# A change to a kernel

A Trainium2 kernel in raw Bass. Each change is traced through the code before it is run; then its result is given, and at the end why.

## The inputs

From the reference program:

~~~python
D_MODEL = 1024
BATCH = 1
SEQ = 1024
DEPTH = 2
DEC_BATCH = 1
DEC_SEQ = 64
PAST_LEN = 256
CHUNK = 64
QBLOCK = 128
ROPE_THETA = 500000.0
EPS = 1e-6
HEAD_DIM = 64
ROT_DIM = HEAD_DIM // 4
A_HEADS = 8
A_KV_HEADS = 2
IDX_HEADS = 8
IDX_DIM = 32
IDX_ROT = IDX_DIM // 4
TOPK_MAX = 256
B_HEADS = 8
Q_RANK = 256
KV_RANK = 128
B_NOPE = 64
B_ROPE = 32
B_VDIM = 64
C_HEADS = 8
D_HEADS = 8
D_FF = 2816
CONV_W = 3
N_EVEN = (DEPTH + 1) // 2
N_ODD = DEPTH // 2
EVEN_SPLIT = [A_HEADS * HEAD_DIM, A_KV_HEADS * HEAD_DIM, A_KV_HEADS * HEAD_DIM,
              IDX_HEADS * IDX_DIM, IDX_DIM, IDX_HEADS, Q_RANK, KV_RANK, B_ROPE]
ODD_SPLIT = [C_HEADS * HEAD_DIM] * 3 + [C_HEADS] + [D_HEADS * HEAD_DIM] * 3
EVEN_IN = sum(EVEN_SPLIT)
ODD_IN = sum(ODD_SPLIT)
EVEN_MIX = A_HEADS * HEAD_DIM + B_HEADS * B_VDIM
ODD_MIX = (C_HEADS + D_HEADS) * HEAD_DIM
kernel_name = 'hybrid_dsa_mla_fox_stickbreak_convffn_step'
~~~

The reference program's inputs, by name, type and shape:

~~~text
x_prompt: float32 [1, 1024, 1024]
x_sample: float32 [1, 64, 1024]
cache_a_k: float32 [1, 1, 256, 2, 64]
cache_a_v: float32 [1, 1, 256, 2, 64]
cache_a_idx_k: float32 [1, 1, 256, 32]
cache_b_latent: float32 [1, 1, 256, 128]
cache_b_rope: float32 [1, 1, 256, 32]
cache_c_k: float32 [1, 1, 256, 8, 64]
cache_c_v: float32 [1, 1, 256, 8, 64]
cache_c_logf: float32 [1, 1, 256, 8]
cache_d_k: float32 [1, 1, 256, 8, 64]
cache_d_v: float32 [1, 1, 256, 8, 64]
state_ffn_conv: float32 [2, 1, 2, 2816]
g_mix: float32 [2, 1024]
g_ffn: float32 [2, 1024]
g_final: float32 [1024]
w_in_even: float32 [1, 1024, 1480]
g_b_q: float32 [1, 256]
g_b_kv: float32 [1, 128]
w_b_uq: float32 [1, 256, 768]
w_b_ukv: float32 [1, 128, 1024]
w_o_even: float32 [1, 1024, 1024]
w_in_odd: float32 [1, 1024, 3080]
b_forget: float32 [1, 8]
w_o_odd: float32 [1, 1024, 1024]
w_up: float32 [2, 1024, 5632]
w_conv: float32 [2, 3, 2816]
b_conv: float32 [2, 2816]
w_down: float32 [2, 2816, 1024]
~~~

## The kernel

This version passes the check below. Parts that the changes do not touch are left out, as marked.

~~~python
import math
from contextlib import ExitStack
import concourse.bass as bass
from concourse import mybir
F32 = mybir.dt.float32
F32R = mybir.dt.float32r
BF16 = mybir.dt.bfloat16
ALU = mybir.AluOpType
ACT = mybir.ActivationFunctionType
AX_X = mybir.AxisListType.X
ds = bass.ds
P = 128
D = 1024
KD = D // P
SEQ, DEC, PAST = 1024, 64, 256
NT = SEQ // P
TOK = SEQ + DEC
KEYS = SEQ + PAST + DEC
OWN = SEQ + PAST
KT = NT + PAST // P + 1
EPS = 1e-6
HD = 64
A_IN, C_IN, D_IN = 1480, 1544, 1536
# ... lines 24 to 31 left out
FROM = 1
class Phase:
    free = []
    last = []
# ... lines 36 to 41 left out
        Phase.last = self.sems
        return self.ctx.__exit__(*a)
    def sb(self, name, shape, dt=F32):
        return self.ctx.enter_context(self.nc.sbuf_tensor(f"{self.name}_{name}", shape, dt))
# ... lines 46 to 49 left out
    def sem(self, name):
        self.sems.append(Phase.free.pop(0))
        return self.sems[-1]
# ... lines 53 to 76 left out
        Phase.last = []
        return self.ctx.enter_context(self.nc.Block())
    @staticmethod
    def provide(nc, ctx):
        Phase.free = [ctx.enter_context(nc.semaphore(f"stage_sem{j}")) for j in range(SEMAPHORES)]
        shared = {x: ctx.enter_context(nc.semaphore(x)) for x in SHARED}
        Phase.unset, Phase.last = Phase.free + list(shared.values()), []
# ... lines 84 to 95 left out
def key_tile(t):
    return (P * (t + 1), 0) if t < NT else (PAST + DEC, SEQ)
# ... lines 98 to 123 left out
        self.tp = [ph.ps("ht0"), ph.ps("ht1")]
# ... lines 125 to 184 left out
FAR = KD - 1
def twin(nc, ctx, name, shape, side="left"):
    raw = ctx.enter_context(nc.sbuf_tensor(name, shape, F32, side=side))
    at = nc.sbuf_top if side == "right" else nc.sbuf_base - 4 * math.prod(shape[1:])
# ... lines 189 to 192 left out
        self.soon = [k for k in range(FAR) if k not in late]
# ... lines 194 to 216 left out
def projection(nc, dram, consts, kind, x_src, g_dram, w_dram, dst, out, pre=None):
# ... lines 218 to 224 left out
    with Phase(nc, f"proj_{kind}") as ph:
        sb, sem = ph.sb, ph.sem
# ... lines 227 to 232 left out
        staged, hhi1 = ph.twin("hhi1", [P, KD, P])
        hhi = [sb("hhi0", [P, KD, P], F32R), hhi1]
        hraw, hlo = zip(*[ph.twin(f"hlo{s}", [P, KD, P]) for s in range(2)])
        def parts(h, c0=0, n=P):
# ... lines 237 to 248 left out
        w_in = [sem(f"w_in{j}") for j in range(2 * ng if pre is None else 1)]
# ... lines 250 to 255 left out
        post, dve_step, passed, kept = sem("post"), sem("dve_step"), sem("passed"), sem("kept")
# ... lines 257 to 261 left out
        if even:
# ... lines 263 to 267 left out
            free, at = sb("free", [P, 2784]), [0]
# ... lines 269 to 369 left out
        def _(act):
# ... lines 371 to 383 left out
            def cache():
                for b in range(2):
                    act.wait_ge(cache_tp, FROM + b + 1)
                    c0 = SEQ + b * P
                    if even:
# ... lines 389 to 391 left out
                        s.activation(dst["krT"][64:96, c0:c0 + P], tq[b][64:96, 3 * P:4 * P], ACT.Copy).then_inc(cache_cp, 1)
                    else:
                        s.activation(dst["kT"][:, :, c0:c0 + P], tq[b][:].rearrange("p (c t) -> p c t", c=4),
                                     ACT.Copy).then_inc(cache_cp, 1)
# ... lines 396 to 407 left out
            def feature_major(i):
                n, q, kk, _ = span(i)
                act.wait_ge(tq_ready, FROM + ntq * i + 1)
                s.activation(dst["qaT" if even else "qT"][:, :, q], tq[0][:].rearrange("p (c t) -> p c t", c=4)[:, :, 0:n],
                             ACT.Copy, scale=HD ** -0.5).then_inc(tq_act, 1)
                act.wait_ge(tq_ready, FROM + ntq * i + 2)
                if even:
# ... lines 415 to 417 left out
                    s.activation(dst["krT"][64:96, kk], tq[1][64:96, 3 * P:3 * P + n], ACT.Copy).then_inc(tq_act, 1)
                else:
                    s.activation(dst["kT"][:, :, kk], tq[1][:].rearrange("p (c t) -> p c t", c=4)[:, :, 0:n],
                                 ACT.Copy).then_inc(tq_act, 1)
            def up_query(i):
                for g in range(2):
                    act.wait_ge(qb_mm, FROM + 2 * i + g + 1)
                    s.activation(qb[:, 4 * g:4 * g + 4, :].rearrange("p h d -> p (h d)"), tq[g][:, 0:384],
                                 ACT.Copy).then_inc(qb_cp, 1)
            def up_query_T(i):
                for g in range(2):
# ... lines 429 to 431 left out
                    s.activation(qbT[:, 4 * g:4 * g + 4, :], tq[g][0:96, :].rearrange("p (h t) -> p h t", h=4),
                                 ACT.Copy, scale=96 ** -0.5).then_inc(qbT_ready, 1)
# ... lines 434 to 441 left out
            for i, slot in steps(act):
# ... lines 443 to 456 left out
                act.wait_ge(kept, FROM + i)
                for g in range(ng):
                    act.wait_ge(mm_ready, FROM + ng * i + g + 1)
                    n = span(i)[0]
                    s.activation(proj[0:n, go[g]:go[g] + gw[g]], mm[g][0:n, 0:gw[g]], ACT.Copy).then_inc(half_act if is_last(i) else proj_act, 1)
# ... lines 462 to 467 left out
                if even:
# ... lines 469 to 474 left out
                    s.activation(nst[:, 2:4], nst[:, 0:2], ACT.Sqrt, bias=norm.eps[:]).then_inc(rt_done, 1)
# ... lines 476 to 479 left out
                s.activation(one(dst["v"], vt), proj[:, vs], ACT.Copy).then_inc(kept, 1)
# ... lines 481 to 486 left out
        def rope(v, dve, i, src, tab, nh, hd, off, half, cnt):
# ... lines 488 to 492 left out
            v.tensor_tensor(r[0], x1, cos, ALU.mult).then_inc(dve_rope, 1)
            v.tensor_tensor(r[1], x2, sin, ALU.mult).then_inc(dve_rope, 1)
            v.tensor_tensor(r[2], x1, sin, ALU.mult).then_inc(dve_rope, 1)
            v.tensor_tensor(r[3], x2, cos, ALU.mult).then_inc(dve_rope, 1)
            dve.wait_ge(dve_rope, FROM + cnt + 4)
            v.tensor_tensor(x1, r[0], r[1], ALU.subtract).then_inc(dve_rope, 1)
            v.tensor_tensor(x2, r[2], r[3], ALU.add).then_inc(dve_rope, 1)
# ... lines 500 to 502 left out
        def _(dve):
# ... lines 504 to 511 left out
            def scale(i, slot):
# ... lines 513 to 523 left out
            def latents(i):
# ... lines 525 to 528 left out
                v.scalar_tensor_tensor(lat, proj[:, 1320:1448], nst[:, 5:6], gkv[:], ALU.mult, ALU.mult).then_inc(dve_step, 1)
# ... lines 530 to 534 left out
            def feature_major(i):
# ... lines 536 to 538 left out
                v.tensor_scalar(dst["qiT"][:, :, q], tq[2][:, 0:2 * P].rearrange("p (c t) -> p c t", c=2)[:, :, 0:n],
                                32 ** -0.5, None, ALU.mult).then_inc(cqT_ready, 1)
# ... lines 541 to 586 left out
            for g in range(ng):
                dve.wait_ge(half_act, FROM + g + 1)
                z = proj[0:DEC, go[g]:go[g] + gw[g]]
                v.tensor_tensor(z, mm[g][DEC:P, 0:gw[g]], z, ALU.add).then_inc(proj_act, 1)
# ... lines 591 to 699 left out
ALL = [(p, t) for p in range(PAIRS) for t in range(TILES)]
SAMPLE_LAST = ([(p, t) for p in range(2) for t in range(6)] + [(p, t) for p in range(2) for t in (6, 7)] +
# ... lines 702 to 710 left out
        return sum(len(self.chunks(j)) for j in range(i + 1))
# ... lines 712 to 717 left out
TPB = 3
STEPS = 32
TWICE, SEARCH_ENDS = (16, 25), 29
def search_steps():
    at, done = {}, 0
    for i in range(len(ALL)):
        n = (2 if i in TWICE else 1) if i <= SEARCH_ENDS else 0
        at[i] = list(range(done, done + n))
        done += n
    assert done == STEPS
    return at
# ... lines 729 to 732 left out
class Groups:
    def __init__(self, order, copier, expands):
        self.of = []
        self.copied_by, self.place = [], []
        counts = {"act": 0, "dve": 0}
        self.jobs = {}
        for i, (p, t) in enumerate(order):
# ... lines 740 to 747 stand in the diff
                counts[by] += 1
                self.copied_by.append(by)
                self.place.append(counts[by])
                seq.append((len(self.place) - 1, what))
                if what[0] == "x":
# ... lines 753 to 758 left out
def attention(nc, dram, consts, kind, src, home, fetch=None, soon=None):
    ident, ident_bf = consts["ident"], consts["ident_bf"]
    stick, mla, fox, dsa = kind == "d", kind == "b", kind == "c", kind == "a"
    mask = None if dsa else consts[{"b": "mask_chunk", "c": "mask_causal", "d": "mask_strict"}[kind]]
    units = Units(SAMPLE_LAST if dsa else ALL)
    order, chunks, chunks_until = units.order, units.chunks, units.chunks_until
    n_units = len(order)
    def copier(what, x, j):
        if what == "x":
            return "dve" if j % 2 else "act"
        if mla or stick:
            return "act"
        return "act" if x == 0 else "dve"
    groups = Groups(order, copier, mla)
    with Phase(nc, f"att_{kind}", "sync") as ph:
# ... lines 774 to 781 stand in the diff
            up = sb("up", [P, n_top], mybir.dt.int32)
            counted = {"dve": sem("counted_dve"), "act": sem("counted_act")}
            settled, cand_ready = sem("settled"), sem("cand_ready")
        if mla or dsa:
            top, work, spare, told = src["top"], src["work"], src["top"]["spare"], sem("told")
            scratch = below if mla else sb("scratch", [P, 2 * SEQ], BF16)
            tie, beyond = scratch[:, 0:SEQ], scratch[:, SEQ:2 * SEQ]
        ahead = 3 if stick or mla else 2
        ring = ahead + 1
        prob = [[sb(f"prob{s}{h}", [P, SEQ]) for h in range(2)] for s in range(ring)]
        if mla or fox:
# ... lines 793 to 798 left out
        S = [ph.ps(f"s{h}", (P, SEQ)) for h in range(2)]
        TP = [ph.ps(f"tp{g}") for g in range(TPB)]
        O = ph.ps("o")
        cleared, staged = sem("cleared"), sem("staged")
# ... lines 803 to 817 left out
        def scores_of(i, h, n, c=None):
            half, c0, cw = chunks(i)[c or 0]
            w = key_tile(order[i][1])[0] if c is None else cw
            return S[h][0:n, 512 * half:512 * half + w]
        def hidden_of(t, n, w):
            if dsa:
                b0 = src["bias_at"][t]
                return src["bias"][0:n, b0:b0 + w]
            b0 = 0 if mla and t == NT else SEQ - P - (w - n)
# ... lines 827 to 858 left out
        def _(pool):
# ... lines 860 to 863 left out
            if fox:
                g.memset(src["qT"][:, :, TOK:], 0.0).then_inc(staged, 1)
# ... lines 866 to 870 left out
            for i, (p, t) in enumerate(order):
                n, w = queries(t), key_tile(t)[0]
                for h in range(2):
# ... lines 874 to 876 left out
                    g.tensor_scalar(pr, pr, rr[0:n, c:c + 1], 1.0, ALU.mult, ALU.mult).then_inc(prob_ready[h], 1)
        @block.tensor
        def _(pe):
            tt = nc.tensor
            def scores(i, c):
                p, t = order[i]
                k0 = key_tile(t)[1]
                n = P if fox else queries(t)
                half, c0, cw = chunks(i)[c]
                before = units.before_in_bank(i, half)
                if before is not None:
                    for h in range(2):
                        if stick:
                            pe.wait_ge(taken_done[h], FROM + before[1])
                        else:
# ... lines 892 to 898 stand in the diff
                for h in range(2):
                    last = tt.matmul(scores_of(i, h, n, c), asked(p, h, t, n), keys(p, h, k0 + c0, k0 + c0 + cw),
                                     start=True, stop=not fox and not masked)
                    if not fox and not masked:
                        last.then_inc(s_ready[h], 1)
                if fox:
                    for h in range(2):
                        hp = slice(h * HD, (h + 1) * HD)
                        tt.matmul(scores_of(i, h, n, c), src["fq"][hp, p, t * P:t * P + n],
                                  src["fk"][hp, p, k0 + c0:k0 + c0 + cw], start=False, stop=True).then_inc(s_ready[h], 1)
                if masked:
# ... lines 910 to 926 stand in the diff
                if x >= TPB:
                    pe.wait_ge(copied[groups.copied_by[x - TPB]], FROM + groups.place[x - TPB])
# ... lines 929 to 935 stand in the diff
                        last = tt.transpose(tp[0:r, (b % 4) * P:(b % 4) * P + n],
                                            prob[i % ring][a][0:n, b * P:b * P + r], ident[0:n, 0:n])
                last.then_inc(tp_ready, 1)
            def transposed(i, group):
                for x, (what, a, j) in groups.of[i]:
                    if what == "t" and j == group:
                        piece(i, x, what, a, j)
            def expanded(i):
                for x, (what, a, j) in groups.of[i]:
                    if what == "x":
                        piece(i, x, what, a, j)
            def products(i):
                p, t = order[i]
                n, s, w = queries(t), i % 2, key_tile(t)[0]
                if i:
                    pe.wait_ge(o_out, FROM + i)
# ... lines 952 to 958 stand in the diff
                for g in range(2):
                    for b, r in blocks(t, g):
                        for h in range(2):
# ... lines 962 to 970 stand in the diff
                for c in range(len(chunks(i))):
                    scores(i, c)
            for i in range(n_units):
                for c in range(2):
# ... lines 975 to 977 left out
                if i:
                    expanded(i)
                    products(i - 1)
            products(n_units - 1)
        def copy_piece(eng, by, x, i, what, a, j):
            act = by == "act"
            copy = (lambda o, z: nc.scalar.activation(o, z, ACT.Copy)) if act else nc.vector.tensor_copy
            eng.wait_ge(tp_ready, FROM + x + 1)
            tp = TP[x % TPB]
            if what == "x":
# ... lines 988 to 991 left out
                else:
                    b0 = 4 * (j - 6)
                    b1 = min(b0 + 4, KT - 1)
# ... lines 995 to 1009 left out
        def pieces_of(eng, by, i, kind, group=None):
            for x, (what, a, j) in groups.of[i]:
                if groups.copied_by[x] == by and what == kind and group in (None, j):
                    copy_piece(eng, by, x, i, what, a, j)
        @block.scalar
        def _(act):
            s_ = nc.scalar
            def sigmoids(i, c):
                p, t = order[i]
                n, c0, cw = queries(t), chunks(i)[c][1], chunks(i)[c][2]
                for h in range(2):
# ... lines 1021 to 1023 left out
                    s_.activation(rest[i % 2][h][0:n, c0:c0 + cw], scores_of(i, h, n, c), ACT.Sigmoid,
                                  scale=-1.0).then_inc(rest_done[h], 1)
                for h in range(2):
                    if i >= ring:
                        act.wait_ge(tp_ready, FROM + groups.transposed(i - ring))
                    s_.activation(prob[i % ring][h][0:n, c0:c0 + cw], scores_of(i, h, n, c), ACT.Sigmoid).then_inc(taken_done[h], 1)
            def output(i):
# ... lines 1031 to 1033 left out
                s_.activation(home[:, p, t * P:t * P + n], O[:, 0:n], ACT.Copy).then_inc(o_out, 1)
            def exponential(i, h):
# ... lines 1036 to 1042 left out
                s_.activation(z, z, ACT.Exp, bias=nm[0:n, c], scale=-1.0, accum_out=rs[0:n, c]).then_inc(exp_done[h], 1)
            def count_below(step):
                if step:
                    act.wait_ge(cand_ready, FROM + step)
                for j in range(BY_DVE, n_top):
                    w = work[SEARCHED[j]]
                    s_.activation(below[:, wide[j]:wide[j + 1]], w[:], ACT.Sign, bias=top["cand"][:, j:j + 1].bitcast(F32), scale=-1.0,
                                  accum_out=top["cnt"][:, j:j + 1]).then_inc(counted["act"], 1)
            if stick:
# ... lines 1052 to 1054 left out
                for i in range(n_units):
                    if i >= 2:
                        output(i - 2)
                    for c in range(2):
                        pieces_of(act, "act", i, "t", c)
                        if i + ahead < n_units and c < len(chunks(i + ahead)):
                            sigmoids(i + ahead, c)
                for i in (n_units - 2, n_units - 1):
# ... lines 1063 to 1072 stand in the diff
                first, second = ((i + 2, 0), (i + 2, 1)) if ahead == 3 else ((i + 1, 1), (i + 2, 0))
                pieces_of(act, "act", i, "t", 0)
                if first[0] < n_units:
                    exponential(*first)
                if mla and len(SEARCH_AT[i]) > 1:
                    count_below(SEARCH_AT[i][0])
                pieces_of(act, "act", i, "t", 1)
                if second[0] < n_units:
                    exponential(*second)
                if i:
                    pieces_of(act, "act", i, "x")
                if mla and SEARCH_AT[i]:
                    count_below(SEARCH_AT[i][-1])
            if not mla:
                s_.preload_act_table_set("sqrt_and_others")
        @block.vector
        def _(dve):
            v_ = nc.vector
            def peak(i, h):
# ... lines 1092 to 1104 left out
                v_.tensor_tensor_reduce(prob[s][h][0:n, 0:w], scores_of(i, h, n), hidden_of(t, n, w), -1.0, 3.0e38,
                                        ALU.add, ALU.min, nm[0:n, c]).then_inc(max_done[h], 1)
            def best_scores(r):
                dve.wait_ge(found, FROM + 2 * r)
                v_.max(best[0:DEC, :], src["work"][NT][0:DEC, :]).then_inc(found, 1)
            def without_best(r):
                w = src["work"][NT][0:DEC, :]
                dve.wait_ge(found, FROM + 2 * r + 1)
                v_.match_replace(w, best[0:DEC, :], w, GONE).then_inc(found, 1)
            def sample_mask():
                w, at = src["work"][NT][0:DEC, :], src["bias_at"][NT]
                dve.wait_ge(found, FROM + 2 * rounds)
                v_.tensor_scalar(src["bias"][0:DEC, at:at + key_tile(NT)[0]], w, -3.2e38, NEG, ALU.is_gt, ALU.mult).then_inc(found, 1)
            def over_sum(i, h):
# ... lines 1119 to 1123 left out
                v_.reciprocal(rr[0:n, c], rs[0:n, c]).then_inc(rcp_done[h], 1)
            def scan(i, h):
# ... lines 1126 to 1131 left out
                v_.tensor_tensor_scan(left[i % 2][h][0:n, SEQ - w:SEQ][:, ::-1], r, r, 1.0, ALU.mult, ALU.bypass).then_inc(scan_done[h], 1)
            def weigh(i, h):
# ... lines 1134 to 1140 left out
                v_.tensor_tensor(pr, pr, left[i % 2][h][0:n, SEQ - w + 1:SEQ + 1], ALU.mult).then_inc(prob_ready[h], 1)
            def output(i):
# ... lines 1143 to 1145 left out
                v_.tensor_copy(home[:, p, t * P:t * P + n], O[:, 0:n]).then_inc(o_out, 1)
# ... lines 1147 to 1153 left out
            def settle(step):
                for by, n in (("dve", BY_DVE), ("act", n_top - BY_DVE)):
                    dve.wait_ge(counted[by], FROM + n * (step + 1))
                v_.tensor_tensor(top["ok"][:], top["cnt"][:], top["limit"][:], ALU.is_le).then_inc(settled, 1)
                dve.wait_ge(settled, FROM + 2 * step + 1)
                if step:
                    v_.copy_predicated(top["bits"][:], top["ok"][:], top["cand"][:]).then_inc(settled, 1)
                else:
                    v_.tensor_scalar(top["bits"][:], top["ok"][:], 1.0, None, ALU.subtract).then_inc(settled, 1)
                dve.wait_ge(settled, FROM + 2 * step + 2)
                if step + 1 < STEPS:
                    v_.tensor_scalar(top["cand"][:], top["bits"][:], 1 << (30 - step), None, ALU.bitwise_xor).then_inc(cand_ready, 1)
# ... lines 1166 to 1171 left out
            def next_float():
                a = slice(BY_DVE, n_top)
                not_above(range(BY_DVE, n_top)).then_inc(told, 1)
                v_.tensor_scalar(up[:, a], top["bits"][:, a], 31, 1, ALU.arith_shift_right, ALU.bitwise_or).then_inc(told, 1)
                dve.wait_ge(told, FROM + 2)
                v_.tensor_tensor(top["ok"][:, a], top["cnt"][:, a], top["over"][:, a], ALU.is_le).then_inc(told, 1)
                v_.tensor_tensor(top["cand"][:, a], top["bits"][:, a], up[:, a], ALU.add).then_inc(told, 1)
                dve.wait_ge(told, FROM + 4)
                v_.copy_predicated(top["bits"][:, a], top["ok"][:, a], top["cand"][:, a]).then_inc(told, 1)
                dve.wait_ge(told, FROM + 5)
            def room_for_ties():
                not_above(range(n_top)).then_inc(told, 1)
                dve.wait_ge(told, FROM + 6)
                v_.tensor_tensor(spare[:], top["cnt"][:], top["over"][:], ALU.subtract).then_inc(told, 1)
                dve.wait_ge(told, FROM + 7)
                v_.tensor_scalar(spare[:], spare[:], TIE, None, ALU.mult).then_inc(told, 1)
                dve.wait_ge(told, FROM + 8)
            def select(t, told_before, part):
# ... lines 1190 to 1194 left out
                if part == 0:
                    dve.wait_ge(told, FROM + told_before)
                    v_.tensor_scalar(tied, w, bar, -TIE, ALU.is_equal, ALU.mult).then_inc(told, 1)
                elif part == 1:
                    v_.tensor_scalar(out, w, bar, -TIE, ALU.is_lt, ALU.mult).then_inc(told, 1)
                elif part == 2:
                    dve.wait_ge(told, FROM + told_before + 1)
                    v_.tensor_tensor_scan(left_over, tied, tied, spare[:, j:j + 1], ALU.add, ALU.bypass).then_inc(told, 1)
                elif part == 3:
                    dve.wait_ge(told, FROM + told_before + 3)
                    v_.scalar_tensor_tensor(left_over, left_over, 0.0, tied, ALU.is_lt, ALU.mult).then_inc(told, 1)
                else:
                    dve.wait_ge(told, FROM + told_before + 4)
                    v_.tensor_tensor(out, left_over, out, ALU.add).then_inc(told, 1)
            if stick:
                def remain(i):
                    for h in range(2):
                        scan(i, h)
                    for h in range(2):
                        weigh(i, h)
                for i in range(ahead - 1):
                    remain(i)
# ... lines 1217 to 1226 stand in the diff
            for h in range(2):
                over_sum(0, h)
            over_sum(1, 0)
            for i in range(n_units):
                if dsa and ROUNDS_FROM <= i < ROUNDS_FROM + rounds:
                    best_scores(i - ROUNDS_FROM)
                for c in range(2):
                    pieces_of(dve, "dve", i, "t", c)
                if i + 1 < n_units:
                    over_sum(i + 1, 1)
                if mla and len(SEARCH_AT[i]) > 1:
# ... lines 1238 to 1241 left out
                if mla and len(SEARCH_AT[i]) > 1:
                    settle(SEARCH_AT[i][0])
                if i:
                    pieces_of(dve, "dve", i, "x")
# ... lines 1246 to 1254 left out
                if mla and SEARCH_AT[i]:
                    settle(SEARCH_AT[i][-1])
                if mla and i == SEARCH_ENDS + 1:
                    next_float()
                if mla and i == SEARCH_ENDS + 2:
                    room_for_ties()
                if mla and i in CHOSEN_B:
# ... lines 1262 to 1267 left out
BY_DVE = 3
TIE = 2.0 ** 100
def search_state(sb):
    n = len(SEARCHED)
    I32 = mybir.dt.int32
# ... lines 1273 to 1278 stand in the diff
    eng.dma_start(soon["q"][p % 2][:], dram["qbT"][2 * p:2 * p + 2].rearrange("h d t -> d h t")).then_inc(soon["q_in"][p % 2], 16)
def index_scores(nc, dram, consts, src, soon):
    with Phase(nc, "index") as ph:
        sb, sem = ph.sb, ph.sem
        work = src["work"]
# ... lines 1284 to 1294 stand in the diff
        def _(sp):
            for p in range(2):
                load_up(sp, dram, soon, p)
                load_queries(sp, dram, soon, p)
        @block.tensor
        def _(pe):
            for u, (t, c0, cw, c) in enumerate(units):
                k0 = key_tile(t)[1] + c0
# ... lines 1303 to 1313 stand in the diff
            g.memset(bias[:, at[0]:at[2]], 0.0).then_inc(set_up, 1)
            pool.wait_ge(set_up, FROM + 1)
            for t in range(2):
# ... lines 1317 to 1331 stand in the diff
            v.memset(top["cand"][:].bitcast(F32), 0.0)
            for j, t in enumerate(SEARCHED):
                w = key_tile(t)[0]
                v.memset(top["over"][:, j:j + 1], float(w - TOPK_P))
                v.memset(top["limit"][:, j:j + 1], float(w - TOPK_P if j < BY_DVE else w + 1 - 2 * TOPK_P))
            for u, (t, c0, cw, c) in enumerate(units):
# ... lines 1338 to 1354 stand in the diff
def group(g):
    return slice(32 * g, 32 * g + 8)
def forget(nc, consts, dst, out):
    with Phase(nc, "forget", "sync") as ph:
        sb, sem = ph.sb, ph.sem
        fc, bf, past = dst["fc"], dst["bf"], dst["past"]
        u = sb("u", [P, KT, 8])
        e = sb("e", [P, KT, 8])
        lf = sb("lf", [P, KT, GROUPS])
        lfT = sb("lfT", [GROUPS, KEYS])
        cum = sb("cum", [GROUPS, KEYS])
        high = sb("high", [GROUPS, KEYS], F32R)
        fk, fq = sb("fk", [GROUPS, KEYS], F32R), sb("fq", [GROUPS, TILES * P], F32R)
        place = sb("place", [GROUPS, 4, P], F32R)
        tp = [ph.ps(f"tp{b}") for b in range(4)]
# ... lines 1370 to 1381 left out
        def move(eng, by, j, copy):
            what, p, c0, n = pieces[j]
            eng.wait_ge(spread, FROM + j + 1)
            copy(dst[what][:, p, c0:c0 + n], tp[j % 4][:, 0:n]).then_inc(moved[by], 1)
# ... lines 1386 to 1390 left out
        def _(sp):
            sp.wait_ge(logf_done, FROM + 1)
            sp.dma_start(out["p_c_logf"].rearrange("(t p) h -> p t h", p=P), u[:, 0:NT, :]).then_inc(stored, 16)
            sp.dma_start(out["s_c_logf"], u[0:DEC, KT - 1, :]).then_inc(stored, 16)
# ... lines 1395 to 1406 left out
        def _(dve):
            v = nc.vector
            v.tensor_tensor(u[:], fc[:], bf[:].unsqueeze(1).to_broadcast([P, KT, 8]), ALU.add).then_inc(biased, 1)
# ... lines 1410 to 1432 left out
            v.tensor_copy(lfT[:, bank(1)], tp[1][0:GROUPS, :]).then_inc(tp_out["dve"], 1)
            dve.wait_ge(tp_out["dve"], FROM + 1)
            dve.wait_ge(tp_out["act"], FROM + 1)
            for n, (c0, c1) in enumerate(((0, SEQ), (SEQ, KEYS))):
# ... lines 1437 to 1439 left out
                v.tensor_tensor_scan(cum[:, c0:c1], a, a, 0.0, ALU.add, ALU.bypass).then_inc(summed, 1)
# ... lines 1441 to 1451 left out
        def _(act):
# ... lines 1453 to 1456 left out
            s.activation(e[:], e[:], ACT.Exp, scale=-1.0).then_inc(exp_done, 1)
            act.wait_ge(exp_done, FROM + 1)
            s.activation(e[:], e[:], ACT.Ln, bias=1.0).then_inc(ln_done, 1)
            for b in (0, 2):
                act.wait_ge(tp_ready, FROM + b + 1)
                n = bank(b).stop - bank(b).start
                s.activation(lfT[:, bank(b)], tp[b][0:GROUPS, 0:n], ACT.Copy).then_inc(tp_out["act"], 1)
# ... lines 1464 to 1472 left out
        def _(pe):
# ... lines 1474 to 1485 left out
            for j, (what, p, c0, n) in enumerate(pieces):
                if j >= 4:
                    pe.wait_ge(moved["dve" if j % 2 else "act"], FROM + (j - 4) // 2 + 1)
                nc.tensor.matmul(tp[j % 4][:, 0:n], place[:, p, :], rows_of[what][:, c0:c0 + n], start=True, stop=True).then_inc(spread, 1)
def output_projection(nc, dram, consts, layer, pre, x_src, xres, mixed, hlow, nxt):
    with Phase(nc, f"out_{layer}") as ph:
        sb, sem = ph.sb, ph.sem
# ... lines 1493 to 1502 left out
        w_in, w_hi, w_lo = sem("w_in"), sem("w_hi"), sem("w_lo")
# ... lines 1504 to 1515 left out
        def _(sp):
            def load_x(i, slot):
                if is_last(i):
                    sp.dma_start(xres[0:DEC, NT, :], x_src[1]).then_inc(x_in[slot], 16)
# ... lines 1520 to 1543 left out
        def _(act):
            s = nc.scalar
            def split_w(g):
                c = slice(512 * g, 512 * g + 512)
                for k in pre.order:
                    if g == 0 and k == FAR:
                        act.wait_ge(w_in, FROM + 16)
                    elif g == 0:
                        pre.wait(act, k)
                    s.activation(whi[:, k, c], raw_of[k][:, c], ACT.Copy).then_inc(w_hi, 1)
            def high(i, slot):
# ... lines 1555 to 1557 left out
                for j in range(2):
                    s.activation(ahi[slot][:, 4 * j:4 * j + 4, 0:n], half(i, j), ACT.Copy).then_inc(a_hi, 1)
# ... lines 1560 to 1580 left out
        def _(dve):
# ... lines 1582 to 1595 left out
            def add(i, slot):
                n = span(i)[0]
                dve.wait_ge(x_in[slot], FROM + 8 * i + (8 if slot else 16))
                for g in range(2):
                    dve.wait_ge(mm_ready, FROM + 2 * i + g + 1)
                    xs = one(xres, i)[0:n, g * 512:(g + 1) * 512]
                    v.tensor_tensor(xs, mm[g][0:n, :], xs, ALU.add).then_inc(half_added if is_last(i) else added, 1)
                    if is_last(i):
                        dve.wait_ge(half_added, FROM + g + 1)
                        v.tensor_tensor(xs, mm[g][DEC:P, :], xs, ALU.add).then_inc(added, 1)
# ... lines 1606 to 1658 left out
def conv_ffn(nc, dram, consts, layer, xres, hT, first, out, x_next, fetch):
    wup, wdn = dram["w_up"][layer], dram["w_down"][layer]
    last_layer = x_next is None
    with Phase(nc, f"ffn_{layer}") as ph:
        sb, sem = ph.sb, ph.sem
# ... lines 1664 to 1682 left out
            sem("c0"), sem("c1"), sem("c2"), sem("silu"), sem("a_done"), sem("ahi_done"), sem("alo_done"))
# ... lines 1684 to 1754 left out
        def _(act):
            s = nc.scalar
            def split_up(i, c):
                for s_ in range(2):
# ... lines 1759 to 1762 left out
                    s.activation(uhi[c][:, s_], uraw[c][:, s_], ACT.Copy).then_inc(u_hi, 1)
            def split_down(i):
                act.wait_ge(draw_in, FROM + 16 * i + 16)
                s.activation(dhi[:], draw[:], ACT.Copy).then_inc(d_hi, 1)
            def chunk(i, c):
                for b in range(3):
# ... lines 1769 to 1775 left out
                    for g0, t0, w in gcols(b):
                        j = t0 - TB[b][0]
                        s.activation(G[:, g0:g0 + w], upbank(c, b, 0)[:, j:j + w], ACT.Copy).then_inc(g_out, 1)
                    act.wait_ge(g_out, FROM + 8 * i + 4 * c + (b + 1 if b < 2 else 4))
                    act.wait_ge(silu_done, FROM + m)
                    for g0, t0, w in gcols(b):
                        j = t0 - TB[b][0]
                        last = s.activation(cv[:, 0, j:j + w], G[:, g0 - 2:g0 - 2 + w], ACT.Identity,
                                            scale=ctap[:, c, 0:1], bias=ctap[:, c, 3:4])
# ... lines 1785 to 1791 left out
                    s.activation(ahi[:, c, t0:t0 + n], cv[:, 1, 0:n], ACT.Copy).then_inc(ahi_done, 1)
# ... lines 1793 to 1804 left out
            if last_layer:
                for t in range(TILES):
# ... lines 1807 to 1811 left out
                    s.activation(stat[0:n, 1, t:t + 1], stat[0:n, 0, t:t + 1], ACT.Sqrt,
                                 bias=consts["eps"][0:n]).then_inc(rt, 1)
        @block.vector
        def _(dve):
            v = nc.vector
            def final(t):
# ... lines 1818 to 1823 left out
                v.scalar_tensor_tensor(y[0:n, t % 2, :], xres[0:n, t, :], stat[0:n, 2, t:t + 1], g_final[0:n, :], ALU.mult,
                                       ALU.mult).then_inc(y_ready, 1)
            def split_up(i, c):
                for s_ in range(2):
                    dve.wait_ge(u_hi, FROM + 4 * i + 2 * c + s_ + 1)
# ... lines 1829 to 1833 left out
            def chunk(i, c):
# ... lines 1835 to 1839 left out
                for b in range(3):
# ... lines 1841 to 1855 left out
                    v.tensor_tensor(cv[:, 1, 0:n0], upbank(c, b, 1)[:, 0:n0], cv[:, 1, 0:n0], ALU.mult).then_inc(a_done, 1)
# ... lines 1857 to 1870 left out
            for i, more in turns(dve):
                for c in range(2):
                    chunk(i, c)
                for t in range(TILES):
                    if more and t == NT // 2:
                        split_up(i + 1, 1)
                    for g in range(2):
# ... lines 1878 to 1880 left out
                        v.tensor_tensor(xs, dn[j % 4][0:n, :], xs, ALU.add).then_inc(half_added if t == NT else dn_added, 1)
                    for g in range(2 if t == NT else 0):
                        dve.wait_ge(half_added, FROM + 2 * i + g + 1)
                        xs = xres[0:n, t, g * 512:(g + 1) * 512]
                        v.tensor_tensor(xs, dn[g][DEC:P, :], xs, ALU.add).then_inc(dn_added, 1)
# ... lines 1886 to 1923 left out
def hybrid_step(nc, dram, out):
    with ExitStack() as ctx:
        shared = Phase.provide(nc, ctx)
        def sb(name, shape, dt=F32):
            return ctx.enter_context(nc.sbuf_tensor(name, shape, dt))
# ... lines 1929 to 1932 left out
        def tensor(stack, name, shape, dt=F32, side="left"):
            return stack.enter_context(nc.sbuf_tensor(name, shape, dt, side=side))
        def homes(stack, name, width):
            return [[w[:, k, :] for k in range(FAR)] for w in twin(nc, stack, name, [P, FAR, width], side="right")]
        def ffn_state(layer):
            xres = tensor(ff, f"xres{layer}", [P, TILES, D])
            hlow = twin(nc, ff, f"hlow{layer}", [P, KD, TOK])
# ... lines 1940 to 1944 left out
        x1 = (dram["x1"][0:SEQ], dram["x1"][SEQ:TOK])
        far, wo, ff = ExitStack(), ExitStack(), ExitStack()
        with ExitStack() as even:
            def esb(name, shape, dt=F32):
                return tensor(even, name, shape, dt)
            widths = [key_tile(t)[0] for t in range(TILES)]
            src = {"qaT": esb("qaT", [P, 4, TOK]), "kaT": esb("kaT", [P, KEYS]), "v": esb("va", [P, KT, P]),
                   "qiT": esb("qiT", [P, 2, TOK]), "kiT": esb("kiT", [P, KEYS]), "wi": esb("wi", [P, TILES, 8]),
                   "latT": esb("latT", [P, KEYS]), "krT": esb("krT", [96, KEYS]),
                   "bias_at": [sum(widths[:t]) for t in range(TILES)]}
            projection(nc, dram, consts, "even", x0, dram["g_mix"][0], dram["w_in_even"][0], src, out)
            src["bias"] = esb("bias", [P, sum(widths)], BF16)
            src["work"] = {t: esb(f"scores{t}", [P, widths[t]]) for t in sorted(SEARCHED) + [NT]}
# ... lines 1958 to 1964 stand in the diff
                index_scores(nc, dram, consts, src, soon)
                mixed_b = twin(nc, far, "mixed_b", [P, 4, TOK], side="right")
                attention(nc, dram, consts, "b", src, mixed_b[0], soon=soon)
            mixed_a = twin(nc, far, "mixed_a", [P, 4, TOK], side="right")
# ... lines 1969 to 1974 left out
        soon = twin(nc, far, "wc_soon", [P, FAR - 4, C_IN], side="right")
        wc = [[soon[r][:, k, :] for k in range(FAR - 4)] +
# ... lines 1977 to 1982 left out
        for kind, c0, w in (("c", 0, C_IN), ("d", C_IN, D_IN)):
# ... lines 1984 to 2051 left out
~~~

## The check

Each version is built for the chip and then run in the instruction-level simulator with its race detector on. The run must end, and the outputs must be finite and agree with the reference within bounds. A version can fail by a data race, a semaphore race, a deadlock, NaN or inf, wrong values, a read of memory that it has not written, or a refusal by the build. The simulator fills memory that was never written with NaN and refuses most reads of bytes that still belong to an earlier tile.

## Change 1, to the kernel above

~~~diff
--- before.py
+++ after.py
@@ -740,8 +740,6 @@
             here = [("t", h, g) for g in range(2) for h in range(2) if blocks(t, g)]
             if expands and p + 1 < PAIRS:
                 here += [("x", p + 1, j) for j in EXPAND.get(t, [])]
-            if expands and i == 0:
-                here = [("x", 0, j) for j in range(9)] + here
             seq = []
             for what in here:
                 by = copier(*what)
@@ -774,8 +772,7 @@
         sb, sem = ph.sb, ph.sem
         if mla:
             q, wkv, q_in, w_in = (soon[x] for x in ("q", "wkv", "q_in", "w_in"))
-            k = [[sb(f"k{s}{h}", [96, KEYS]) for h in range(2)] for s in range(2)]
-            v = [sb(f"v{s}", [P, KT, P]) for s in range(2)]
+            k, v = soon["k"], soon["v"]
             n_top = len(SEARCHED)
             wide = [0] + [sum(key_tile(t)[0] for t in SEARCHED[:j + 1]) for j in range(n_top)]
             below = sb("below", [P, wide[-1]], BF16)
@@ -892,7 +889,7 @@
                             pe.wait_ge(max_done[h], FROM + before[0] + 1)
                 if mla and t == 0:
                     pe.wait_ge(q_in[p % 2], FROM + 16 * (p // 2 + 1))
-                    for j in range(6):
+                    for j in range(6 if p else 0):
                         x = groups.jobs[p, j]
                         pe.wait_ge(copied[groups.copied_by[x]], FROM + groups.place[x])
                 masked = queries(t) if stick and c + 1 == len(chunks(i)) else None
@@ -910,17 +907,6 @@
                     for h in range(2):
                         tt.matmul(scores_of(i, h, n, c)[:, cw - masked:cw], ident_bf[:, 0:n], mask[:, 0:masked],
                                   start=False, stop=True).then_inc(s_ready[h], 1)
-            def expand(p, j, o):
-                wv = wkv[p % 2][:].rearrange("p (h x) -> p h x", h=2)[:, :, HD:P]
-                if j < 6:
-                    h, c = j // 3, j % 3
-                    return tt.matmul(o[0:HD, 0:448], wkv[p % 2][:, h * P:h * P + HD],
-                                     src["latT"][:, c * 448:(c + 1) * 448], start=True, stop=True)
-                for b in range(4 * (j - 6), min(4 * (j - 5), KT)):
-                    r = DEC if b == KT - 1 else P
-                    last = tt.matmul(o[0:r, (b % 4) * P:(b % 4 + 1) * P],
-                                     src["latT"][:, b * P:b * P + r], wv, start=True, stop=True)
-                return last
             def piece(i, x, what, a, j):
                 n = queries(order[i][1])
                 tp = TP[x % TPB]
@@ -929,7 +915,7 @@
                 if what == "x":
                     if j == 0:
                         pe.wait_ge(w_in[a % 2], FROM + 16 * (a // 2 + 1))
-                    last = expand(a, j, tp)
+                    last = expand(nc, src, wkv[a % 2], j, tp)
                 else:
                     pe.wait_ge(prob_ready[a], FROM + i + 1)
                     for b, r in blocks(order[i][1], j):
@@ -952,7 +938,7 @@
                 for by in ("act", "dve"):
                     if groups.copied(i, by):
                         pe.wait_ge(copied[by], FROM + groups.copied(i, by))
-                if mla and t == 0:
+                if mla and t == 0 and p:
                     for j in range(6, 9):
                         x = groups.jobs[p, j]
                         pe.wait_ge(copied[groups.copied_by[x]], FROM + groups.place[x])
@@ -962,9 +948,6 @@
                             last = tt.matmul(O[h * HD:(h + 1) * HD, 0:n], values(p, h, b if t < NT else NT + b, r),
                                              pt[s][h][0:r, b, 0:n], start=(b == 0), stop=(b * P + r == w))
                 last.then_inc(pv_done, 1)
-            if mla:
-                expanded(0)
-                pe.wait_ge(staged, FROM + 4)
             if fox:
                 pe.wait_ge(staged, FROM + 1)
             for i in range(ahead):
@@ -1063,10 +1046,6 @@
                     output(i)
                 s_.preload_act_table_set("sqrt_and_others")
                 return
-            if mla:
-                for x in range(2):
-                    s_.activation(k[x][1][64:96, :], src["krT"][64:96, :], ACT.Copy).then_inc(staged, 1)
-                pieces_of(act, "act", 0, "x")
             for i, h in ((0, 0), (0, 1), (1, 0), (1, 1))[:ahead + 1]:
                 exponential(i, h)
             for i in range(n_units):
@@ -1217,10 +1196,6 @@
                 for i in range(n_units - ahead + 1):
                     remain(i + ahead - 1)
                 return
-            if mla:
-                for x in range(2):
-                    v_.tensor_copy(k[x][0][64:96, :], src["krT"][64:96, :]).then_inc(staged, 1)
-                pieces_of(dve, "dve", 0, "x")
             for i in range(ahead):
                 for h in range(2):
                     peak(i, h)
@@ -1273,6 +1248,15 @@
     return {"cnt": sb("top_cnt", [P, n]), "limit": sb("top_limit", [P, n]), "over": sb("top_over", [P, n]),
             "bits": sb("top_bits", [P, n], I32), "cand": sb("top_cand", [P, n], I32), "ok": sb("top_ok", [P, n], I32),
             "spare": sb("top_spare", [P, n])}
+def expand(nc, src, wkv, j, o):
+    wv = wkv[:].rearrange("p (h x) -> p h x", h=2)[:, :, HD:P]
+    if j < 6:
+        h, c = j // 3, j % 3
+        return nc.tensor.matmul(o[0:HD, 0:448], wkv[:, h * P:h * P + HD], src["latT"][:, c * 448:(c + 1) * 448], start=True, stop=True)
+    for b in range(4 * (j - 6), min(4 * (j - 5), KT)):
+        r = DEC if b == KT - 1 else P
+        last = nc.tensor.matmul(o[0:r, (b % 4) * P:(b % 4 + 1) * P], src["latT"][:, b * P:b * P + r], wv, start=True, stop=True)
+    return last
 def load_up(eng, dram, soon, p):
     eng.dma_start(soon["wkv"][p % 2][:], dram["w_b_ukv"][0, :, p * 2 * P:(p + 1) * 2 * P]).then_inc(soon["w_in"][p % 2], 16)
 def load_queries(eng, dram, soon, p):
@@ -1284,11 +1268,17 @@
         relu = [sb(f"relu{s}", [P, 4, 512]) for s in range(2)]
         S = [ph.ps(f"s{s}", (P, 2048)) for s in range(2)]
         s_ready, relu_done, acc_done = sem("s_ready"), sem("relu_done"), sem("acc_done")
-        set_up = sem("set_up")
+        set_up, expanded, kept, first_done = sem("set_up"), sem("expanded"), sem("kept"), sem("first_done")
         block = ph.block()
         qiT, kiT, wi, bias, at, top = (src[x] for x in ("qiT", "kiT", "wi", "bias", "bias_at", "top"))
         order = [NT] + SEARCHED
         units = [(t, c0, min(512, key_tile(t)[0] - c0), c) for t in order for c0 in range(0, key_tile(t)[0], 512) for c in range(2)]
+        jobs_behind = {5: range(0, 3), 9: range(3, 6), 13: range(6, 9)}
+        k, v, wkv = soon["k"], soon["v"], soon["wkv"][0]
+        def freed(u):
+            return sum(len(jobs_behind[x]) for x in jobs_behind if x <= u - 2)
+        def done_until(u):
+            return sum(3 if units[x][3] == 0 else 4 for x in range(u + 1))
         def heads(s, n, cw):
             return S[s][:].rearrange("p (r c) -> p r c", r=4)[0:n, :, 0:cw]
         @block.sync
@@ -1303,11 +1293,17 @@
                 n = queries(t)
                 if u >= 2:
                     pe.wait_ge(relu_done, FROM + u - 1)
+                    pe.wait_ge(kept, FROM + freed(u))
                 for r in range(4):
                     hp = slice(32 * r, 32 * r + 32)
                     last = nc.tensor.matmul(heads(u % 2, n, cw)[:, r, :], qiT[hp, c, t * P:t * P + n], kiT[hp, k0:k0 + cw],
                                             start=True, stop=True)
                 last.then_inc(s_ready, 1)
+                if u in jobs_behind:
+                    pe.wait_ge(relu_done, FROM + u + 1)
+                    pe.wait_ge(soon["w_in"][0], FROM + 16)
+                    for j in jobs_behind[u]:
+                        expand(nc, src, wkv, j, S[u % 2][:, 512 * (j % 3):512 * (j % 3) + 512]).then_inc(expanded, 1)
         @block.gpsimd
         def _(pool):
             g = nc.gpsimd
@@ -1317,15 +1313,34 @@
                 b1 = at[t] + key_tile(t)[0]
                 g.memset(bias[0:P // 2, b1 - P // 2:b1], NEG).then_inc(set_up, 1)
             pool.wait_ge(set_up, FROM + 3)
-            g.memset(bias[DEC:P, at[NT]:at[NT] + key_tile(NT)[0]], 0.0)
+            g.memset(bias[DEC:P, at[NT]:at[NT] + key_tile(NT)[0]], 0.0).then_inc(set_up, 1)
+            for x in range(4):
+                pool.wait_ge(set_up, FROM + 4 + x)
+                g.tensor_copy(k[x // 2][x % 2][64:96, :], src["krT"][64:96, :]).then_inc(set_up, 1)
         @block.scalar
         def _(act):
             for u, (t, c0, cw, c) in enumerate(units):
                 n = queries(t)
                 act.wait_ge(s_ready, FROM + u + 1)
                 if u >= 2:
-                    act.wait_ge(acc_done, FROM + 4 * (u - 1))
+                    act.wait_ge(acc_done, FROM + done_until(u - 2))
                 nc.scalar.activation(relu[u % 2][0:n, :, 0:cw], heads(u % 2, n, cw), ACT.Relu).then_inc(relu_done, 1)
+                if c == 0:
+                    act.wait_ge(relu_done, FROM + u + 1)
+                    nc.scalar.activation(work[t][0:n, c0:c0 + cw], relu[u % 2][0:n, 0, 0:cw], ACT.Copy,
+                                         scale=wi[0:n, t, 0:1]).then_inc(first_done, 1)
+                if u in jobs_behind:
+                    for j in jobs_behind[u]:
+                        act.wait_ge(expanded, FROM + j + 1)
+                        o = S[u % 2][:, 512 * (j % 3):512 * (j % 3) + 512]
+                        if j < 6:
+                            last = nc.scalar.activation(k[0][j // 3][0:HD, (j % 3) * 448:(j % 3 + 1) * 448], o[0:HD, 0:448], ACT.Copy)
+                        else:
+                            b0, b1 = 4 * (j - 6), min(4 * (j - 5), KT - 1)
+                            last = nc.scalar.activation(v[0][:, b0:b1, :].rearrange("p b d -> p (b d)"), o[:, 0:(b1 - b0) * P], ACT.Copy)
+                            if j == 8:
+                                last = nc.scalar.activation(v[0][0:DEC, KT - 1, :], o[0:DEC, (b1 - b0) * P:(b1 - b0 + 1) * P], ACT.Copy)
+                        last.then_inc(kept, 1)
         @block.vector
         def _(dve):
             v = nc.vector
@@ -1338,17 +1353,16 @@
                 n = queries(t)
                 wk = work[t][0:n, c0:c0 + cw]
                 dve.wait_ge(relu_done, FROM + u + 1)
-                for r in range(4):
+                if c == 0:
+                    dve.wait_ge(first_done, FROM + sum(x[3] == 0 for x in units[:u + 1]))
+                for r in range(c == 0, 4):
                     f = wi[0:n, t, 4 * c + r:4 * c + r + 1]
-                    if c == 0 and r == 0:
-                        v.tensor_scalar(wk, relu[u % 2][0:n, r, 0:cw], f, None, ALU.mult).then_inc(acc_done, 1)
-                    else:
-                        dve.wait_ge(acc_done, FROM + 4 * u + r)
-                        v.scalar_tensor_tensor(wk, relu[u % 2][0:n, r, 0:cw], f, wk, ALU.mult, ALU.add).then_inc(acc_done, 1)
+                    dve.wait_ge(acc_done, FROM + done_until(u - 1) + r - (c == 0))
+                    v.scalar_tensor_tensor(wk, relu[u % 2][0:n, r, 0:cw], f, wk, ALU.mult, ALU.add).then_inc(acc_done, 1)
                 w = key_tile(t)[0]
                 if c == 0 or c0 + cw < w:
                     continue
-                dve.wait_ge(acc_done, FROM + 4 * u + 4)
+                dve.wait_ge(acc_done, FROM + done_until(u))
                 if t < NT:
                     v.memset(work[t][0:P // 2, w - P // 2:w], -3.0e38)
 GROUPS = 3 * 32 + 8
@@ -1958,7 +1972,9 @@
             src["best"] = esb("sample_best", [P, 8])
             src["top"] = search_state(esb)
             with ExitStack() as both:
-                soon = {"q": [tensor(both, f"q{s}", [96, 2, TOK]) for s in range(2)],
+                soon = {"k": [[tensor(both, f"k{s}{h}", [96, KEYS]) for h in range(2)] for s in range(2)],
+                        "v": [tensor(both, f"v{s}", [P, KT, P]) for s in range(2)],
+                        "q": [tensor(both, f"q{s}", [96, 2, TOK]) for s in range(2)],
                         "wkv": [tensor(both, f"wkv{s}", [P, 2 * P]) for s in range(2)],
                         "q_in": [shared[f"q_in{s}"] for s in range(2)],
                         "w_in": [shared[f"wkv_in{s}"] for s in range(2)]}
~~~

### Trace

1. Hunks in order.
   - `Groups`: pair 0's nine `x` pieces leave unit 0.
   - `attention`: `k`, `v` come from `soon`.
   - `scores`: waits on jobs 0–5 only if `p`.
   - Local `expand` goes; `piece` calls a global one.
   - `products`: waits on jobs 6–8 only if `p`.
   - PE: `expanded(0)` and `staged` ≥ FROM+4 go.
   - ACT and DVE: krT copies and unit-0 `x` copies go.
   - Global `expand` appears.
   - `index_scores`: three semaphores, `jobs_behind`, `freed`, `done_until`; PE expands into `S[u % 2]`; Pool copies krT rows; ACT makes the first product and copies expansions; DVE counts change.
   - `soon` gains `k`, `v`.

2. Groups. Does any `x` piece of unit 0 remain unserved, given `if i: expanded(i)`? One would need `EXPAND` to hold key 0. In the earlier kernel, `expanded(0)` ran before every transpose, so an `x` piece numbered after unit 0's `t` pieces would have had a `tp_ready` count its copier could not match in that order. That kernel ran, so key 0 is absent. For pair 1 onward the jobs are present, and `6 if p else 0` and `t == 0 and p` keep lookups away from the missing `jobs[0, j]`. The later piece numbers, `place` and counts are all recomputed from the same list.

3. Are there other lookups of `groups.jobs[0, ...]`? The sync block of `attention` is left out, including what gates the reload of `wkv[0]` for pair 2. The printed lines cannot decide it; nothing is concluded from it.

4. Removed waits. `staged` ≥ FROM+4 guarded rows 64:96 of four `k` buffers. The job waits guarded `k[0][h][0:64]` and `v[0]`. `w_in` guarded `wkv[0]`. All these bytes must now be complete by the end of the index phase. That phase already hands `bias` over by a final Pool memset that carried no increment, and `work` by DVE writes; the phase boundary is what carries them, and it carries the new ones equally.

5. Units. `TOPK_MAX` is 256 and `limit` is formed from `w - TOPK_P`. Below tile 8, widths above 256 belong to tiles 2–7; `work` holds these and tile 8. Tile 8 has 320 keys, so one chunk and two units. Tiles 2, 3 give two units each, and tiles 4–7 four each: 2+4+16 = 22. Whatever the order of `SEARCHED`, units come in pairs, so 5, 9, 13 are odd, have c = 1 and use `S[1]`.

6. PE at u = 5. It waits `relu_done` ≥ FROM+4 and `kept` ≥ FROM+0, writes `S[1]`, increments `s_ready`, then waits `relu_done` ≥ FROM+6. That is the ReLU of unit 5, so the bank reader has finished before `expand` writes. ACT needs `s_ready` ≥ FROM+6, already issued, and `acc_done` ≥ FROM+done_until(3) = 3+4+3+4 = 14, which DVE reaches without PE. No cycle there. Then `soon["w_in"][0]` ≥ FROM+16 comes from `load_up` in this same phase.

7. Banks. `S[s]` is 8 KiB, four banks; jobs use banks 0, 1, 2 of `S[1]`. ACT waits `expanded` ≥ FROM+j+1, so while it reads bank 0 PE may write bank 1, and no collision arises. At u = 6 PE uses `S[0]`, after `relu_done` ≥ FROM+5. At u = 7 it returns to `S[1]` with `freed(7)` = 3, at u = 11 with 6, at u = 15 with 9. Jobs 3–5 at u = 9 follow u = 7's wait for 3. Each reuse is ordered by `kept`.

8. Job shapes. j = 0..5: 64 partitions × 448 columns, three times 448 = 1344 = KEYS. j = 6, 7: four blocks of 128 columns, 2 KiB. j = 8: b = 8, 9, 10 at columns 0, 128, 256, with 64 rows for b = 10. ACT reads `o[:, 0:256]` for blocks 8 and 9 and `o[0:64, 256:384]` for block 10. Only written bytes are read. Several `start=True` matmuls in one bank do not accumulate; by the Trainium skill's PSUM page a first matmul clears bits, not data, so earlier blocks stay. Matmuls also finish in program order per the TensorE page, so the increment on `last` covers them. For j = 8 the first ACT copy has no increment of its own; the skill describes the ScalarE queue as strict FIFO, and the increment rides on the later copy. PE's next write there, at u = 15, touches both regions after it. Does FIFO imply the first has completed? ACT must still start and finish the ReLU of unit 14 before DVE and later units proceed, but u = 15's PE does not wait on that. The printed FFN code uses the same `last = s.activation(...)` loop form, though its increment is left out. A small doubt stays.

9. Pool. `set_up` reaches 1, then 3, then 4 with the new increment; copy x waits FROM+4+x. Targets are `k[0][0]`, `k[0][1]`, `k[1][0]`, `k[1][1]`, rows 64:96, in SBUF. ACT writes rows 0:64 only. Disjoint.

10. First product. ACT waits its own `relu_done` ≥ FROM+u+1, then writes `work` with a Copy scaled by `wi[0:n, t, 0:1]`. The Trainium skill's ScalarE page allows a [P,1] pointer scale, and float scales on Copy are used elsewhere. It equals the removed multiply by `wi[.., 4*0+0]`. DVE waits `first_done`: at u = 0 it is 1, at u = 4 it is 3, at u = 20 it is 11.

11. DVE counts. u = 0: r = 1, 2, 3 wait 0, 1, 2. u = 1: r = 0..3 wait 3..6; `done_until(1)` = 7. u = 2 starts at 7. u = 21: `done_until(20)` = 10·7+3 = 73, waits 73..76, end 77. ACT at u overwrites `relu[u % 2]` after `done_until(u-2)`; at u = 2 that is 3. DVE's first add of each even unit already waited for ACT's reading copy, so that reader is covered also. The final memset waits `done_until(u)`, after every write of the tile.

12. Names and space. In the vector block `v = nc.vector` is local; the scalar block sees the outer `v`. `k` takes 4 × 5376 and `v` 2 × 5632 bytes, 32 KiB moved earlier. The index phase adds 16 KiB of `relu`, below the 32 KiB of `prob` in the attention phase beside the same buffers. Three more semaphores come from a pool whose size is left out.

13. Weighing. No printed line leaves an access unordered or a wait unmet. The riskiest new access is `expand` writing into `S[1]` between score units, closed by `relu_done` ≥ FROM+u+1 before it and `kept` ≥ FROM+`freed(u)` after it. What remains is the unseen reload gate and the unseen semaphore pool size. The forecast is a pass.

Verdict before the run: it passes the check (chance of passing: 80 in 100).

### Result

The version passed the check. It also gave the right result on a Trainium2 chip.

## Why change 1 passed

A near version failed with a data race:

~~~text
RaceCondition: Serialization hazard (Pool instruction with Q7 core 4 writing SBUF partitions 64-79 then Pool instruction with Q7 core 0 writing SBUF partitions 64-79): the earlier instruction is Pool instruction #5 and engine Pool is only synchronized with Pool instructions through #4 when the current instruction issues; two Q7 cores both reading, or both writing, the same 16 SBUF partitions at the same time can corrupt data and hang the Pool engine (seen on trn2 hardware). Make the Pool engine wait for the earlier instruction's completion before it issues the current one.
Earlier instruction:
[cut]
~~~

From that version to this one:

~~~diff
--- before.py
+++ after.py
@@ -1309,7 +1309,4 @@
             g = nc.gpsimd
             g.memset(bias[:, at[0]:at[2]], 0.0).then_inc(set_up, 1)
-            for s_ in range(2):
-                for h in range(2):
-                    g.tensor_copy(k[s_][h][64:96, :], src["krT"][64:96, :])
             pool.wait_ge(set_up, FROM + 1)
             for t in range(2):
@@ -1317,5 +1314,8 @@
                 g.memset(bias[0:P // 2, b1 - P // 2:b1], NEG).then_inc(set_up, 1)
             pool.wait_ge(set_up, FROM + 3)
-            g.memset(bias[DEC:P, at[NT]:at[NT] + key_tile(NT)[0]], 0.0)
+            g.memset(bias[DEC:P, at[NT]:at[NT] + key_tile(NT)[0]], 0.0).then_inc(set_up, 1)
+            for x in range(4):
+                pool.wait_ge(set_up, FROM + 4 + x)
+                g.tensor_copy(k[x // 2][x % 2][64:96, :], src["krT"][64:96, :]).then_inc(set_up, 1)
         @block.scalar
         def _(act):
~~~

The easiest place to break is Pool. `g.memset(bias[:, at[0]:at[2]], 0.0)` starts at partition 0, so Q7 core 4 writes partitions 64-79. Each copy into `k[x // 2][x % 2][64:96, :]` starts at partition 64, so core 0 writes 64-79. The bytes are disjoint, and the message's rule applies all the same: two cores writing the same 16 partitions at once can corrupt data and hang Pool. The Trainium skill's GPSIMD page gives the basis: consecutive Pool instructions are no barrier between Q7 cores.

In the near version the four copies stood straight after that memset, before `pool.wait_ge(set_up, FROM + 1)`. The message names core 4, then core 0, on 64-79. The pair is likely that memset and the first copy: among the Pool lines of `index_scores` only that memset starts at 0 and reaches partition 64, and the `bias[DEC:P, ...]` memset sits behind a wait.

Here `pool.wait_ge(set_up, FROM + 1)`, the wait for `FROM + 3` and `pool.wait_ge(set_up, FROM + 4 + x)` come before the copies. The last `bias` memset now increments `set_up`, so copy 0 finds all four memsets complete, and each later copy waits for the one before.

The trace in hindsight. The forecast was right. Step 9 decided the Pool part: it recounted `set_up` correctly and quoted the wait at `FROM+4+x`. It tested only for overlapping bytes between Pool and ACT ("Disjoint") and never asked which Q7 core serves partitions 64-79, so the reason for a wait before the copies was missed.

Step 2 inferred the contents of `EXPAND`, which is left out. Step 3 left the unseen sync block open, step 4 rested on the phase boundary, and step 12 on a semaphore pool whose size is left out. The pass settles for this program that these held, and the doubt in step 8 over the copy without an increment caused no failure in the simulator or the chip run.

To carry over. When Pool instructions with different start partitions are added or moved, work out from each operand's start which Q7 core serves each 16 partitions, and check for a completion wait between them even when their bytes are disjoint.
